# A change to a kernel

A Trainium2 kernel in raw Bass. Each change is traced through the code before it is run; then its result is given, and at the end why.

## The inputs

From the reference program:

~~~python
D_MODEL = 1024
BATCH = 1
SEQ = 512
DEPTH = 1
MEM_LEN = 256
RMS_EPS = 1e-6
RW_HEADS = 8
RW_HEAD_DIM = 64
RW_WIDTH = RW_HEADS * RW_HEAD_DIM
DECAY_LORA = 64
AAA_LORA = 64
LNX_EPS = 64e-5
L2_EPS = 1e-12
SW_HEADS = 8
SW_KV_HEADS = 2
SW_GROUP = SW_HEADS // SW_KV_HEADS
SW_HEAD_DIM = 64
SW_WIDTH = SW_HEADS * SW_HEAD_DIM
SW_KV_WIDTH = SW_KV_HEADS * SW_HEAD_DIM
WINDOW = 128
BLOCK = 128
ROPE_THETA = 10000.0
NEG_INF = -1e30
X_HEADS = 4
X_HEAD_DIM = 128
X_WIDTH = X_HEADS * X_HEAD_DIM
N_BRANCHES = 3
IN_SPLITS = (RW_WIDTH, RW_WIDTH, RW_WIDTH, DECAY_LORA, AAA_LORA, RW_WIDTH,
             SW_WIDTH, SW_KV_WIDTH, SW_KV_WIDTH, SW_WIDTH,
             X_WIDTH, X_WIDTH,
             N_BRANCHES * D_MODEL)
IN_WIDTH = sum(IN_SPLITS)
N_MEM = 256
A_HEADS = 8
HEAD_DIM = 64
A_WIDTH = A_HEADS * HEAD_DIM
IDX_HEADS = 4
IDX_DIM = 64
TOPK_MAX = 256
Q_BLOCK = 128
B_GROUPS = 8
B_WIDTH = D_MODEL - A_WIDTH
CONV_B_WIDTH = 31
MIX_WIDTH = A_WIDTH + B_WIDTH
D_FF = 2816
def setup_inputs(seed=0):
    out = dict(first_inputs(seed))
    for name, value in second_inputs(seed + 1).items():
        if name != "x":
            out[name + "_2"] = value
    return out
def setup_inputs(seed=0):
    import zlib
    import numpy as np
    out = dict(_drawn_inputs(seed))
    spreads = {}
    factors = {'mem_norm_g': 8.0,
     'w2': 3.443,
     'a0': 2.819,
     'k_k': 3.345,
     'lnx_g': 2.698,
     'lnx_b': 8.0,
     'q_norm_g': 8.0,
     'k_norm_g': 8.0,
     'sinks': 8.0,
     'xq_norm_g': 8.0,
     'xk_norm_g': 8.0,
     'norm_mix_g_2': 3.431,
     'conv_b_b_2': 3.574,
     'ln_b_g_2': 5.698,
     'ln_b_b_2': 7.142,
     'norm_cross_g_2': 8.0,
     'norm_mem_g_2': 8.0,
     'norm_ffn_g_2': 3.988,
     'ffn_conv_b_2': 6.032,
     'norm_final_g_2': 2.952}
    for name, (base, spread) in spreads.items():
        noise = np.random.default_rng([zlib.crc32(name.encode()), seed]).standard_normal(out[name].shape)
        drawn = base * np.exp(spread * noise) if base else spread * noise
        out[name] = __import__('jax').numpy.asarray(drawn.astype(out[name].dtype))
    for name, factor in factors.items():
        out[name] = (out[name] * factor).astype(out[name].dtype)
    return out
~~~

## The kernel

This version passes the check below. Parts that the changes do not touch are left out, as marked.

~~~python
import math
from contextlib import ExitStack
import numpy as np
import concourse.bass as bass
from concourse import mybir
P = 128
T = 512
NT = T // P
D = 1024
KD = D // P
M = 256
HD = 64
C = 64
# ... lines 14 to 26 left out
COLS = {}
# ... lines 28 to 73 left out
    after = np.where(col > row, MASKED, 0.0)
# ... lines 75 to 78 left out
class Signal:
    def __init__(self, sem):
        self.sem, self.n = sem, 0
    def inc(self, ins):
        ins.then_inc(self.sem, 1)
        self.n += 1
def build(nc, xt, memt, mem2t, weights, cols_d, cst_d, wa2_d, pos_d, pos2_d, out_d):
# ... lines 86 to 90 left out
    ADD, SUB, MUL, MAX, MIN = ALU.add, ALU.subtract, ALU.mult, ALU.max, ALU.min
    with ExitStack() as ctx:
        def sb(name, shape, dt=f32):
            return ctx.enter_context(nc.sbuf_tensor(name, shape, dt))
        def signal(name):
            return Signal(ctx.enter_context(nc.semaphore(name)))
# ... lines 97 to 103 left out
        sq = sb("sq", [P, 4, T])
        tmp = sb("tmp", [P, 4, T])
# ... lines 106 to 121 left out
        kk, bb = take(4, T), take(4, T)
# ... lines 123 to 138 left out
        gexp = sb("gexp", [P, 4, 8])
        end_attn = top[0]
        top[0] = arena2
        bT, kT, vT = take(T), take(T), take(T)
        aT = take(8, P)
        RB = take(8, P)
        RK = tmp[:, 1:4:2, :]
        AK = take(8, C)
        WU = take(8, P)
        pair_of_chunks = WU.rearrange("p a b -> p (a b)")
        AB, XX = (pair_of_chunks[:, i * 8 * C:(i + 1) * 8 * C].rearrange("p (a b) -> p a b", a=8) for i in range(2))
        XT, YT = take(8, C), take(8, C)
        ML = take(2, 8, C)
# ... lines 152 to 157 stand in the diff
        gn_sq = arena[:, arena2:arena2 + 4 * T].rearrange("p (a b) -> p a b", a=4)
        rwy = memq
# ... lines 160 to 199 left out
        def set_sums(name, n):
# ... lines 201 to 206 left out
            else:
                at = wsum8[:, n % 2]
# ... lines 209 to 218 left out
        def con(name, i=0, n=P):
            o, m = CST[name]
            return cst[:, o + i * n:o + (i + 1) * n]
        def tok(t, n=P):
            return slice(t * n, (t + 1) * n)
# ... lines 224 to 229 left out
        v_done, v_read = signal("vbank_done"), signal("vbank_read")
        a_done, a_read = signal("abank_done"), signal("abank_read")
        o_done, o_read = signal("obank_done"), signal("obank_read")
# ... lines 233 to 237 left out
        lora_ready, decay_ready, exps_ready, head_done, rk_ready = (signal(n) for n in (
            "lora_ready", "decay_ready", "exps_ready", "head_done", "rk_ready"))
# ... lines 240 to 250 stand in the diff
        rel_ready, rel_used = signal("rel_ready"), signal("rel_used")
        tap_ready, tap_added, squares_ready = signal("tap_ready"), signal("tap_added"), signal("conv_squares_ready")
# ... lines 253 to 275 left out
        GATES = (4, 5, 0, 1, 2, 3, 6, 7)
# ... lines 277 to 283 left out
        GATE_SETS = len(GATES)
        GATE_PAIRS = 7 + 2 + 2
# ... lines 286 to 309 left out
        FILL1 = stage_groups("attention fill", "gates")
        CROSSKV = [(who, n or KD) for who, n in stage_groups("cross kv", "conv norm")]
        GATED = [("dve", 4), ("dve", 4), ("dve", 4), ("act", 2), ("dve", 4), ("dve", 4)] * GATE_SETS
# ... lines 313 to 341 left out
        CHUNKS = []
# ... lines 343 to 362 left out
        for g, (_, n) in enumerate(groups):
# ... lines 364 to 371 left out
        for m, (_, a, b, at) in enumerate(CHUNKS):
# ... lines 373 to 429 left out
        def sparse_jobs():
            jobs = []
            for b in range(NT):
# ... lines 433 to 435 left out
                for p0 in range(0, 4, n):
                    for u_ in range(2):
# ... lines 438 to 441 left out
                        jobs.append((nk, HD ** -0.5, score, mask, None, pv,
                                     lambda o, rows=rows, n=n: o[rows, 0:n * P].rearrange("p (i t) -> p i t", i=n),
# ... lines 444 to 468 left out
        SCALED_BY_POOL = (6, 7)
        MEM_ORDER = (4, 5, 6, 7, 0, 1, 2, 3)
        v_of_jobs = []
        P_BEFORE = 8 + 16
        O_BEFORE = P_BEFORE + (2 + 2 * 5 + 2) * NT
        KK_AT = 8
        KK_TILES = {9: (0, 1, 2), 10: (3,)}
        TANH_AT = (11, 17, 20, 23)
        KEYS_AT = (13, 18, 21, 24)
# ... lines 478 to 488 left out
        SIDE = {"b": lambda b, i: b, "i": lambda b, i: i % 2, "s": lambda b, i: b ^ (i % 2)}
        CROSSED = ("b", "i", "b", "i", "s", "b")
        TURNED = ("s", "s", "s", "b", "i")
        def place(kind, b, i):
            return {"b": 4 * b + i, "i": 4 * (i % 2) + 2 * (i // 2) + b, "s": 4 * (b ^ (i % 2)) + i}[kind]
        def head_at(kind, at):
            return [(b, i) for b in range(2) for i in range(4) if place(kind, b, i) == at][0]
        block = ctx.enter_context(nc.Block())
        @block.tensor
        def _(pe):
            mm = nc.tensor.matmul
# ... lines 500 to 688 left out
            def fill(work, pairs=1):
                for _ in range(pairs):
                    next(work, None)
# ... lines 692 to 726 left out
            def take_bank(kind):
                b0, done, read = rings[kind]
                n = state[kind]
                state[kind] += 1
                if n >= 2:
                    pe.wait_ge(read.sem, n - 1)
                return bank[b0 + n % 2]
            def take_pair(kind):
                _, _, read = rings[kind]
                n = state[kind]
                state[kind] += 2
                if n:
                    pe.wait_ge(read.sem, n)
                return {"v": vpair, "a": apair, "o": opair}[kind]
            def norm_sums(ones, norms, tiles, n=T, first=0):
                for i in range(norms):
                    o = take_bank("a")
                    for c in range(tiles):
                        state["sq"] += 1
                        pe.wait_ge(sq_ready.sem, state["sq"])
# ... lines 747 to 875 left out
            inject[KK_AT].append(lambda: norm_sums(con("head_ones"), 4, 1))
            pe.wait_ge(wa2_in.sem, 16)
            attention(memory_jobs() + window_jobs(), work, inject=inject, first=8)
            finish(work)
# ... lines 880 to 994 stand in the diff
                    mm(ov, WU[:, at, HD:P], RB[:, at, :], start=True, stop=False)
                    last = mm(ov, vT[:, tok(hd, HD)], RK[:, hd % 2, tok(i)], start=False, stop=True)
                v_done.inc(last)
                pe.wait_ge(tm_ready.sem, 4 * (t + 1))
                o = take_pair("o")
                last = [None, None]
                for i in range(4):
                    for c in range(2):
# ... lines 1003 to 1008 stand in the diff
                for i in range(4):
                    for c in range(2):
                        cr = slice(64 * c, 64 * c + 64)
                        for hd, _, p0, at in heads[2 * i:2 * i + 2]:
                            mm(o[p0:p0 + 64, c, tok(i, HD)], bT[cr, tok(hd, HD)], WU[cr, at, HD:P], start=True, stop=False)
# ... lines 1014 to 1048 stand in the diff
                single("v", con("head_ones"), rwy[:, i, :])
                fill(last_fill)
            fill(last_fill)
            pe.wait_ge(v_read.sem, state["v"])
# ... lines 1053 to 1070 left out
            pe.wait_ge(v_read.sem, state["v"])
            pe.wait_ge(o_read.sem, state["o"])
# ... lines 1073 to 1120 left out
            pe.wait_ge(o_read.sem, state["o"])
            pe.wait_ge(v_read.sem, state["v"])
# ... lines 1123 to 1157 left out
            fast_stage("cross o", oc, lambda: pe.wait_ge(o_read.sem, state["o"] - 2), lambda: pe.wait_ge(o_read.sem, state["o"]))
# ... lines 1159 to 1243 left out
        def _(act):
# ... lines 1245 to 1255 left out
            def do(ins, sig=act_chain):
                sig.inc(ins)
                act.wait_ge(sig.sem, sig.n)
# ... lines 1259 to 1266 left out
            def a_in():
                st["a"] += 1
                act.wait_ge(a_done.sem, st["a"])
                return bank[4 + (st["a"] - 1) % 2]
# ... lines 1271 to 1296 left out
            def silu_in(dst):
                o = dense_in()
                n = st["th"]
                if n >= 2:
                    act.wait_ge(silu_done.sem, n - 1)
# ... lines 1302 to 1321 left out
            def read_through(reading, stage_, pairs):
                while reading["done"] < through(stage_, pairs):
                    if stage_[reading["done"]][0] == "act":
                        reading["todo"].pop(0)()
                    reading["done"] += 1
            def attention(jobs, stage_=(), todo=(), fills=even_fills, before={}, first=99, outputs=False):
# ... lines 1328 to 1331 left out
                for i in range(n + 3 if outputs else n + 2):
# ... lines 1333 to 1348 left out
                    if i < n:
# ... lines 1350 to 1355 left out
                        if mask is None:
                            act.wait_ge(v_done.sem, v_of[i] + 1)
# ... lines 1358 to 1364 left out
                    if 2 <= i <= n + 1:
# ... lines 1366 to 1368 left out
                        if outputs and i >= 4:
                            act.wait_ge(o_done.sem, o_base + i - 3 + paired_with(i - 4, first))
                        elif st["pt"] > 2:
                            act.wait_ge(o_done.sem, st["pt"] - 2 + (i >= 4 and paired_with(i - 4, first)))
# ... lines 1373 to 1376 left out
                    for j in taken_in(i + 1, n, first) if outputs else ():
                        view, dst = jobs[j][6:8]
                        st["o"] += 1
                        act.wait_ge(o_done.sem, st["o"] + paired_with(j, first))
                        do_at(fn(dst, view(bank[6 + (st["o"] - 1) % 2]), ACT.Copy), o_read, st["o"])
                read_through(reading, stage_, 4 * len(stage_))
            def a_read_inc(n=1):
                act.sem_inc(a_read.sem, n)
                a_read.n += n
            def a_pair():
                st["a"] += 2
                act.wait_ge(a_done.sem, st["a"])
                return apair
            def token_rows(dst):
                do(fn(dst, a_in()[:, :], ACT.Copy), tm_ready)
                a_read_inc()
            def crossed(dst, src):
                do(fn(dst[:, 0:4], src[:, :, 0], ACT.Copy))
                do(fn(dst[0:64, 4:8], src[64:128, :, 1], ACT.Copy))
                do(fn(dst[64:128, 4:8], src[0:64, :, 1], ACT.Copy), tm_ready)
# ... lines 1397 to 1430 left out
            def silu_of(n):
                if n >= 2:
                    act.wait_ge(silu_done.sem, n - 1)
# ... lines 1434 to 1484 left out
            act.wait_ge(head_done.sem, 4)
# ... lines 1486 to 1516 stand in the diff
            norms([rwy[:, i, :] for i in range(4)], 1, 1.0 / HD, col("eps_lnx"))
            bufs["lo"] = sq
# ... lines 1519 to 1664 left out
        def _(dve):
# ... lines 1666 to 1675 left out
            def do(ins, sig=dve_chain):
                sig.inc(ins)
                dve.wait_ge(sig.sem, sig.n)
            def signal_now(sig):
                dve.sem_inc(sig.sem, 1)
                sig.n += 1
            def tt(out, a, b, op, sig=dve_chain):
                do(V.tensor_tensor(out, a, b, op), sig)
# ... lines 1684 to 1689 left out
            def copy(out, a, sig=dve_chain):
                do(V.tensor_copy(out, a), sig)
            def v_in(later=0):
                st["v"] += 1
                dve.wait_ge(v_done.sem, st["v"] + later)
                return bank[2 + (st["v"] - 1) % 2]
# ... lines 1696 to 1700 left out
            def read_through(reading, stage_, pairs):
                while reading["done"] < through(stage_, pairs):
                    f = reading["todo"].pop(0)
                    if f is not None:
                        f()
                    reading["done"] += 1
# ... lines 1707 to 1797 left out
            def attention(jobs, stage_=(), todo=(), fills=even_fills, after={}, first=99, outputs=True, later={}):
# ... lines 1799 to 1823 left out
                for i in range(n + 4):
# ... lines 1825 to 1845 left out
                    for j in taken_in(i, n, first):
# ... lines 1847 to 1852 left out
                        dve.wait_ge(o_done.sem, st["o"] + paired_with(j, first))
# ... lines 1854 to 1908 left out
            def fast_weights(name, n, parts=range(4)):
                g = start[name] + n * (6 if name == "gates" else 1)
                if n >= 2 and name != "gates":
                    dve.wait_ge(dense_done.sem, g - 1)
                a, b = (panel(group_panel(g) + i) for i in range(2))
                a11, a12, a21, a22 = a[:, 0:4], a[:, 4:8], b[:, 0:4], b[:, 4:8]
                out = [o.rearrange("p (a b) -> p a b", a=4) for o in set_sums(name, n)]
                for i in parts:
                    l, r_, op = ((a21, a22, ADD), (out[0], a11, SUB), (a11, a21, SUB), (a12, out[1], SUB))[i]
                    tt(out[i], l, r_, op, wsum_ready)
# ... lines 1919 to 2019 left out
            after[12] = lambda: dve.wait_ge(silu_done.sem, 8)
            shifted(0)
            dve.wait_ge(silu_done.sem, 4)
# ... lines 2023 to 2039 left out
            def last_quarter():
                a, _ = halves_of(dense_in())
# ... lines 2042 to 2049 stand in the diff
                j = GATES[n // 2 * 2 + i]
                o = dense_in()
# ... lines 2052 to 2054 left out
            reading = {"done": 0, "todo": [f for n in range(GATE_SETS) for f in (
                first_quarter, second_quarter, third_quarter, last_quarter,
                lambda n=n: gated(n, 0), lambda n=n: gated(n, 1))]}
            def v_pair():
                st["v"] += 2
                dve.wait_ge(v_done.sem, st["v"])
                return vpair
            def o_pair():
                st["o"] += 2
                dve.wait_ge(o_done.sem, st["o"])
                return opair
            def each_head(name, n, i=0):
                return con(name, i, n).unsqueeze(1).broadcast_to([P, 8, n])
            def by_bank(a):
                return a.rearrange("p (b i) t -> p b i t", b=2)
            def mask_by_bank(name, i=0):
# ... lines 2071 to 2124 stand in the diff
                o = v_in()
# ... lines 2126 to 2152 stand in the diff
            for i in range(4):
                o = v_in()
                stt(rwy[:, i, :], o[:, :], -1.0 / HD, rwy[:, i, :], MUL, ADD, v_read)
# ... lines 2156 to 2173 left out
            def fast_operand(src, k, n=1):
                def part(k_, late):
                    return src[:, k_:k_ + n, late * HT:late * HT + HT]
                ks = slice(k % 4, k % 4 + n)
                t1, t2, t3, t4 = (t[:, ks] for t in t_of)
# ... lines 2179 to 2479 left out
        def _(pool):
            G = nc.gpsimd
            def do(ins, sig=pool_chain):
                sig.inc(ins)
                pool.wait_ge(sig.sem, sig.n)
            dst = [y[:, n] for y in (yc, yb, ya) for n in range(4)]
            for n in range(12):
                pool.wait_ge(th_ready.sem, n + 1)
                if n < 4:
                    do(G.tensor_scalar(thz[:, n % 2], thz[:, n % 2], 0.5, 0.5, MUL, ADD))
                else:
# ... lines 2491 to 2504 stand in the diff
            pool.dma_start(mem2_raw, mem2t).then_inc(mem2_in.sem, 16)
# ... lines 2506 to 2597 left out
    for name, src in (("q_g", "q_norm_g"), ("k_g", "k_norm_g")):
# ... lines 2599 to 2628 left out
~~~

## The check

Each version is built for the chip and then run in the instruction-level simulator with its race detector on. The run must end, and the outputs must be finite and agree with the reference within bounds. A version can fail by a data race, a semaphore race, a deadlock, NaN or inf, wrong values, a read of memory that it has not written, or a refusal by the build. The simulator fills memory that was never written with NaN and refuses most reads of bytes that still belong to an earlier tile.

## Change 1, to the kernel above

~~~diff
--- before.py
+++ after.py
@@ -152,6 +152,15 @@
         MT, NN = take(2, 4 * HD), take(2, 4 * HD)
         St = cst[:, CST["restart"][0]:CST["restart"][0] + 8 * HD].rearrange("p (a b) -> p a b", a=2)
         late = take(2, T)
+        def four(a):
+            return a.rearrange("p (b i t) -> p b i t", b=2, i=4)
+        def heads_of(a):
+            return a.rearrange("p b (i t) -> p b i t", i=4)
+        first_tile = [b_.rearrange("p (b i) t -> p b i t", b=2) for b_ in (AB, XX, XT, YT)]
+        second_tile = [[four(a) for a in (sq[:, 2], sq[:, 3], late[:, 0], late[:, 1])],
+                       [heads_of(a[:, i:i + 2, 0:2 * P]) for a in (kk, bb) for i in (0, 2)]]
+        AB_, XX_, XT_, YT_ = ([[first_tile[n], second_tile[p_][n]] for p_ in range(2)] for n in range(4))
+        ML_ = [ML[:, i].rearrange("p (b i) t -> p b i t", b=2) for i in range(2)]
         gate_sums, gate_out = take(4, T), take(2, T)
         top[0] = max(top[0], end_attn)
         partial = [sq[:, 0], sq[:, 1], sq[:, 2], sq[:, 3], trig[:, 0], trig[:, 1], late[:, 0], late[:, 1]]
@@ -240,11 +249,13 @@
         th_ready, silu_done = signal("th_ready"), signal("silu_done")
         rope_done = signal("rope_done")
         bias_ready, exp_done, p_ready, pt_ready = (signal(n) for n in ("bias_ready", "exp_done", "p_ready", "pt_ready"))
-        tm_ready, gram_ready, ml_ready, ml_free, wu_ready, state_ready, y_ready = (signal(n) for n in (
-            "tm_ready", "gram_ready", "ml_ready", "ml_free", "wu_ready", "state_ready", "y_ready"))
+        tm_ready, ml_ready, wu_ready, state_ready, y_ready = (signal(n) for n in (
+            "tm_ready", "ml_ready", "wu_ready", "state_ready", "y_ready"))
         xx_ready, xt_ready = signal("first_xx_ready"), signal("xt_ready")
         xx_next = signal("xx_of_next_level_ready")
         mn_ready, av_ready = signal("mn_ready"), signal("av_ready")
+        ab_ready, ak_ready, rkb_ready, rb_ready = (signal(n) for n in (
+            "strict_gram_ready", "ak_gram_ready", "rk_gram_ready", "rb_gram_ready"))
         lnx_ready = signal("lnx_ready")
         merged_ready = signal("merged_ready")
         block1_done, glu_ready, glu_used, u_ready = (signal(n) for n in ("block1_done", "glu_ready", "glu_used", "u_ready"))
@@ -880,115 +891,89 @@
             ybs, ycs = ([y[:, c, :] for c in range(4)] for y in (yb, yc))
             work = gate_stream(ybs, ycs)
             gates_from = state["o"]
-            n_ml = 0
             pe.wait_ge(head_done.sem, 4)
             heads = [(2 * i + b, i, 64 * b, 4 * b + i) for i in range(4) for b in range(2)]
-            for t in range(NT):
-                def gram(o, lhs, rhs):
-                    last = [None, None]
-                    for hd, i, p0, _ in heads:
-                        last[hd % 2] = mm(o[:, hd % 2, tok(i)], lhs[p0:p0 + 64, i, tok(t)], rhs[p0:p0 + 64, i, tok(t)],
-                                          start=True, stop=True)
-                    return last
-                def chunk_gram(o, slot_, lhs, rhs):
-                    last = [None, None]
-                    for hd, i, p0, _ in heads:
-                        at = (4 * slot_ + i) * C
+            def gram(t, o, lhs, rhs):
+                last = [None, None]
+                for hd, i, p0, _ in heads:
+                    last[hd % 2] = mm(o[:, hd % 2, tok(i)], lhs[p0:p0 + 64, i, tok(t)], rhs[p0:p0 + 64, i, tok(t)],
+                                      start=True, stop=True)
+                return last
+            def chunk_gram(t, o, slot_, lhs, rhs):
+                last = [None, None]
+                for hd, i, p0, _ in heads:
+                    at = (4 * slot_ + i) * C
+                    for c in range(2):
+                        cols_ = tok(2 * t + c, C)
+                        last[hd % 2] = mm(o[64 * c:64 * c + 64, hd % 2, at:at + C], lhs[p0:p0 + 64, i, cols_],
+                                          rhs[p0:p0 + 64, i, cols_], start=True, stop=True)
+                return last
+            def crossed_gram(t, o, lhs, rhs):
+                for hd, i, p0, _ in heads:
+                    if hd % 2:
                         for c in range(2):
                             cols_ = tok(2 * t + c, C)
-                            last[hd % 2] = mm(o[64 * c:64 * c + 64, hd % 2, at:at + C], lhs[p0:p0 + 64, i, cols_],
-                                              rhs[p0:p0 + 64, i, cols_], start=True, stop=True)
-                    return last
-                def crossed_gram(o, lhs, rhs):
-                    for hd, i, p0, _ in heads:
-                        if hd % 2:
-                            for c in range(2):
-                                cols_ = tok(2 * t + c, C)
-                                last = mm(o[64 - 64 * c:128 - 64 * c, 1, (4 + i) * C:(5 + i) * C], lhs[p0:p0 + 64, i, cols_],
-                                          rhs[p0:p0 + 64, i, cols_], start=True, stop=True)
-                    return last
-                def quad_products(o, banks, lhs, rhs, rows_in, rows_out, n=C):
-                    last = [None, None]
-                    for q in range(4):
-                        for c in range(2):
-                            for side in range(2):
-                                b, i = head_at(banks, 4 * side + q)
-                                k0, m0 = (64 * (c ^ (SIDE[rows](b, i) if rows else 0)) for rows in (rows_in, rows_out))
-                                last[side] = mm(o[m0:m0 + 64, side, q * n:(q + 1) * n], lhs(b, i)[k0:k0 + 64, :],
-                                                rhs(b, i)[k0:k0 + 64, :], start=True, stop=True)
-                    return last
-                def of(buf, kind="b"):
-                    return lambda b, i: buf[:, place(kind, b, i), :]
-                def transposed(src):
-                    o = take_bank("a")
-                    for i in range(4):
-                        last = nc.tensor.transpose(o[:, tok(i)], src[:, i, tok(t)], con("ident"))
-                    a_done.inc(last)
+                            last = mm(o[64 - 64 * c:128 - 64 * c, 1, (4 + i) * C:(5 + i) * C], lhs[p0:p0 + 64, i, cols_],
+                                      rhs[p0:p0 + 64, i, cols_], start=True, stop=True)
+                return last
+            def quad_products(o, banks, lhs, rhs, rows_in, rows_out, n=C, slot_=0):
+                last = [None, None]
+                for q in range(4):
+                    at = 4 * slot_ * C + q * n
+                    for c in range(2):
+                        for side in range(2):
+                            b, i = head_at(banks, 4 * side + q)
+                            k0, m0 = (64 * (c ^ (SIDE[rows](b, i) if rows else 0)) for rows in (rows_in, rows_out))
+                            last[side] = mm(o[m0:m0 + 64, side, at:at + n], lhs(b, i)[k0:k0 + 64, :],
+                                            rhs(b, i)[k0:k0 + 64, :], start=True, stop=True)
+                return last
+            def of(buf, kind="b"):
+                return lambda b, i: buf[:, place(kind, b, i), :]
+            def head(buf, kind="b"):
+                return lambda b, i: buf[:, place(kind, b, i) // 4, place(kind, b, i) % 4, :]
+            def transposed(t, src):
+                o = take_bank("a")
+                for i in range(4):
+                    last = nc.tensor.transpose(o[:, tok(i)], src[:, i, tok(t)], con("ident"))
+                a_done.inc(last)
+            def inverse_grams(t):
+                o = take_pair("v")
+                v_done.inc(chunk_gram(t, o, 0, bb, kk)[0])
+                v_done.inc(crossed_gram(t, o, bb, kk))
                 o = take_pair("o")
-                for last in gram(o, bb, r):
-                    o_done.inc(last)
+                last = chunk_gram(t, o, 0, kk, bb)
+                if t % 2 == 0:
+                    last = chunk_gram(t, o, 1, k, kk)
+                for ins in last:
+                    o_done.inc(ins)
+            def rb_gram(t):
+                o = take_pair("o")
+                for ins in gram(t, o, bb, r):
+                    o_done.inc(ins)
+            def rk_gram(t):
                 o = take_pair("v")
-                v_done.inc(chunk_gram(o, 0, bb, kk)[0])
-                v_done.inc(crossed_gram(o, bb, kk))
-                if t == 0:
-                    pe.wait_ge(o_read.sem, gates_from)
-                fill(work, 4)
-                o = take_pair("v")
-                chunk_gram(o, 0, kk, bb)
-                for last in chunk_gram(o, 1, k, kk):
-                    v_done.inc(last)
-                transposed(kk)
-                transposed(v)
-                fill(work, 4)
-                for l in range(1, 6):
-                    n_ml += 1
-                    rows, next_rows, turned = CROSSED[l - 1], CROSSED[l], TURNED[l - 1]
-                    xx_kind, xt_kind = (CROSSED[l - 2], TURNED[l - 2]) if l > 1 else ("b", "b")
-                    pe.wait_ge(ml_ready.sem, n_ml)
-                    if l == 1:
-                        pe.wait_ge(xx_ready.sem, t + 1)
-                    else:
-                        pe.wait_ge(xx_next.sem, 4 * t + l - 1)
-                    if l == 2:
-                        pe.wait_ge(gram_ready.sem, 3 * t + 2)
-                        pe.wait_ge(tm_ready.sem, 4 * t + 2)
-                        o = take_pair("a")
-                        for last in quad_products(o, "b", of(AK), lambda b, i: vT[:, tok(2 * i + b, HD)], None, "b"):
-                            a_done.inc(last)
-                    o = take_pair("v")
-                    for last in quad_products(o, rows, of(ML[:, n_ml % 2]), of(XX, xx_kind), None, rows):
-                        v_done.inc(last)
-                    fill(work, 2 if l < 5 else 4)
-                    pe.wait_ge(y_ready.sem, n_ml)
-                    pe.wait_ge(xt_ready.sem, n_ml + t)
-                    if l < 5:
-                        o = take_pair("a")
-                        for last in quad_products(o, rows, of(XT, xt_kind), of(YT, rows), rows, None):
-                            a_done.inc(last)
-                    o = take_pair("o")
-                    for last in quad_products(o, turned, of(YT, rows), of(XT, xt_kind), rows, next_rows):
-                        o_done.inc(last)
-                    if l < 5:
-                        fill(work, 2)
-                        if l in (2, 3):
-                            transposed(bb if l == 2 else k)
-                    else:
-                        o = take_pair("v")
-                        for last in gram(o, k, r):
-                            v_done.inc(last)
-                fill(work, 4)
-                pe.wait_ge(xt_ready.sem, n_ml + t + 1)
+                for ins in gram(t, o, k, r):
+                    v_done.inc(ins)
+            def keys_by_values(t):
+                pe.wait_ge(ak_ready.sem, t + 1)
+                pe.wait_ge(tm_ready.sem, 4 * t + 2)
+                o = take_pair("a")
+                for ins in quad_products(o, "b", of(AK), lambda b, i: vT[:, tok(2 * i + b, HD)], None, "b"):
+                    a_done.inc(ins)
+            def weighted(t):
+                pe.wait_ge(xt_ready.sem, 12 * (t // 2) + 11 + t % 2)
                 pe.wait_ge(av_ready.sem, t + 1)
                 o = take_pair("a")
-                for last in quad_products(o, "b", of(XT, TURNED[4]), of(aT), "b", None, P):
-                    a_done.inc(last)
-                fill(work, 4)
+                for ins in quad_products(o, "b", head(XT_[t // 2][t % 2], TURNED[4]), of(aT), "b", None, P):
+                    a_done.inc(ins)
+            def outputs_and_states(t):
                 pe.wait_ge(wu_ready.sem, t + 1)
-                pe.wait_ge(gram_ready.sem, 3 * t + 3)
+                pe.wait_ge(rb_ready.sem, t + 1)
                 o = take_bank("v")
                 for hd, i, p0, at in heads:
                     last = mm(o[p0:p0 + 64, tok(i)], WU[:, at, 0:HD], RB[:, at, :], start=True, stop=True)
                 v_done.inc(last)
+                pe.wait_ge(rkb_ready.sem, t + 1)
                 o = take_bank("v")
                 for hd, i, p0, at in heads:
                     ov = o[p0:p0 + 64, tok(i)]
@@ -1003,6 +988,8 @@
                         cr = slice(64 * c, 64 * c + 64)
                         for hd, _, p0, at in heads[2 * i:2 * i + 2]:
                             last[c] = mm(o[p0:p0 + 64, c, tok(i, HD)], WU[cr, at, 0:HD], bT[cr, tok(hd, HD)], start=True, stop=True)
+                if t % 2 == 0:
+                    last = chunk_gram(t + 1, o, 1, k, kk)
                 for ins in last:
                     o_done.inc(ins)
                 o = take_pair("v")
@@ -1014,35 +1001,102 @@
                             last[c] = mm(o[p0:p0 + 64, c, tok(i, HD)], kT[cr, tok(hd, HD)], vT[cr, tok(hd, HD)], start=False, stop=True)
                 for ins in last:
                     v_done.inc(ins)
-                fill(work, 4 if 0 < t < NT - 1 else 8)
-                pe.wait_ge(mn_ready.sem, t + 1)
-                if t == NT - 1:
+            def state_products(cc):
+                pe.wait_ge(state_ready.sem, cc)
+                s = St[:, cc % 2]
+                o = take_bank("v")
+                for hd in range(8):
+                    i, p0 = hd // 2, 64 * (hd % 2)
+                    last = mm(o[p0:p0 + 64, i * C:(i + 1) * C], s[p0:p0 + 64, i * HD:(i + 1) * HD],
+                              r[p0:p0 + 64, i, tok(cc, C)], start=True, stop=True)
+                v_done.inc(last)
+                if cc < 7:
+                    o = take_bank("v")
+                    for hd in range(8):
+                        i, p0 = hd // 2, 64 * (hd % 2)
+                        last = mm(o[p0:p0 + 64, i * HD:(i + 1) * HD], MT[p0:p0 + 64, cc % 2, i * HD:(i + 1) * HD],
+                                  s[p0:p0 + 64, i * HD:(i + 1) * HD], start=True, stop=True)
+                    v_done.inc(last)
+            for p in range(NT // 2):
+                t0, t1 = 2 * p, 2 * p + 1
+                inverse_grams(t0)
+                if p == 0:
+                    pe.wait_ge(o_read.sem, gates_from)
+                fill(work, 8)
+                inverse_grams(t1)
+                transposed(t0, kk)
+                transposed(t0, v)
+                fill(work, 8)
+                for l in range(1, 6):
+                    rows, next_rows, turned = CROSSED[l - 1], CROSSED[l], TURNED[l - 1]
+                    xx_kind, xt_kind = (CROSSED[l - 2], TURNED[l - 2]) if l > 1 else ("b", "b")
+                    if l == 1:
+                        rb_gram(t0)
+                    if l == 2:
+                        keys_by_values(t0)
+                    o = take_pair("v")
+                    for i in range(2):
+                        pe.wait_ge(ml_ready.sem, 10 * p + 2 * (l - 1) + i + 1)
+                        if l == 1:
+                            pe.wait_ge(xx_ready.sem, 2 * p + i + 1)
+                        else:
+                            pe.wait_ge(xx_next.sem, 8 * p + 2 * (l - 2) + i + 1)
+                        last = quad_products(o, rows, head(ML_[i]), head(XX_[p][i], xx_kind), None, rows, slot_=i)
+                    for ins in last:
+                        v_done.inc(ins)
+                    fill(work, 4)
+                    if l < 5:
+                        o = take_pair("a")
+                        for i in range(2):
+                            pe.wait_ge(y_ready.sem, 10 * p + 2 * (l - 1) + i + 1)
+                            pe.wait_ge(xt_ready.sem, 12 * p + 2 * (l - 1) + i + 1)
+                            last = quad_products(o, rows, head(XT_[p][i], xt_kind), head(YT_[p][i], rows), rows, None, slot_=i)
+                        for ins in last:
+                            a_done.inc(ins)
+                    o = take_pair("o")
+                    for i in range(2):
+                        pe.wait_ge(y_ready.sem, 10 * p + 2 * (l - 1) + i + 1)
+                        pe.wait_ge(xt_ready.sem, 12 * p + 2 * (l - 1) + i + 1)
+                        last = quad_products(o, turned, head(YT_[p][i], rows), head(XT_[p][i], xt_kind), rows, next_rows, slot_=i)
+                    for ins in last:
+                        o_done.inc(ins)
+                    if l == 5:
+                        rk_gram(t0)
+                    fill(work, 4)
+                    if l in (2, 3):
+                        transposed(t0, bb if l == 2 else k)
+                weighted(t0)
+                fill(work, 4)
+                outputs_and_states(t0)
+                transposed(t1, kk)
+                transposed(t1, v)
+                fill(work, 8)
+                transposed(t1, bb)
+                transposed(t1, k)
+                pe.wait_ge(mn_ready.sem, t0 + 1)
+                if t0:
+                    state_products(2 * t0)
+                rb_gram(t1)
+                keys_by_values(t1)
+                fill(work, 4)
+                state_products(2 * t0 + 1)
+                fill(work, 4)
+                rk_gram(t1)
+                weighted(t1)
+                fill(work, 4)
+                outputs_and_states(t1)
+                fill(work, 4)
+                if p:
                     finish(work)
                     last_fill = plain_sets("gates a", 4)
                     pe.wait_ge(o_read.sem, state["o"])
-                for c in range(2):
-                    cc = 2 * t + c
-                    if cc == 0:
-                        continue
-                    if cc == 7:
-                        fill(last_fill)
-                    pe.wait_ge(state_ready.sem, cc)
-                    s = St[:, cc % 2]
-                    o = take_bank("v")
-                    for hd in range(8):
-                        i, p0 = hd // 2, 64 * (hd % 2)
-                        last = mm(o[p0:p0 + 64, i * C:(i + 1) * C], s[p0:p0 + 64, i * HD:(i + 1) * HD],
-                                  r[p0:p0 + 64, i, tok(cc, C)], start=True, stop=True)
-                    v_done.inc(last)
-                    if cc < 7:
-                        o = take_bank("v")
-                        for hd in range(8):
-                            i, p0 = hd // 2, 64 * (hd % 2)
-                            last = mm(o[p0:p0 + 64, i * HD:(i + 1) * HD], MT[p0:p0 + 64, c, i * HD:(i + 1) * HD],
-                                      s[p0:p0 + 64, i * HD:(i + 1) * HD], start=True, stop=True)
-                        v_done.inc(last)
-                    if c == 0 and t < NT - 1:
-                        fill(work, 4)
+                pe.wait_ge(mn_ready.sem, t1 + 1)
+                state_products(2 * t1)
+                if p:
+                    fill(last_fill)
+                else:
+                    fill(work, 4)
+                state_products(2 * t1 + 1)
             fill(last_fill)
             for i in range(4):
                 pe.wait_ge(lnx_ready.sem, 1)
@@ -1486,31 +1540,46 @@
             act.wait_ge(silu_done.sem, 12)
             reading = {"done": 0, "todo": [gate] * GATE_SETS}
             act.wait_ge(o_read.sem, 24)
-            for t in range(NT):
-                read_through(reading, GATED, 2 * GATE_PAIRS * t)
+            def keys_and_values(t):
                 if t:
                     act.wait_ge(mn_ready.sem, t)
-                o = a_in()
-                crossed(aT[:, :, 0:HD], o[:, :].rearrange("p (i b d) -> p i b d", i=4, b=2))
+                crossed(aT[:, :, 0:HD], a_in()[:, :].rearrange("p (i b d) -> p i b d", i=4, b=2))
                 a_read_inc()
                 token_rows(vT)
+            def weighted_values():
+                o = a_pair()
+                do(fn(aT.rearrange("p (b i) d -> p b i d", b=2)[:, :, :, HD:P],
+                      o[:, :, 0:4 * HD].rearrange("p b (i d) -> p b i d", i=4), ACT.Copy), av_ready)
+                a_read_inc(2)
+            def weights_out():
+                o = a_pair()
+                do(fn(WU.rearrange("p (b i) d -> p b (i d)", b=2), o[:, :, :], ACT.Copy), wu_ready)
+                a_read_inc(2)
+            for p in range(NT // 2):
+                u0 = 44 * p
+                keys_and_values(2 * p)
+                read_through(reading, GATED, u0 + 8)
                 for l in range(1, 6):
                     if l == 2:
-                        o = a_pair()
-                        do(fn(aT.rearrange("p (b i) d -> p b i d", b=2)[:, :, :, HD:P],
-                              o[:, :, 0:4 * HD].rearrange("p b (i d) -> p b i d", i=4), ACT.Copy), av_ready)
-                        a_read_inc(2)
+                        weighted_values()
                     if l < 5:
                         o = a_pair()
-                        do(fn(XX.rearrange("p (b i) t -> p b (i t)", b=2), o[:, :, 0:4 * C], ACT.Copy), xx_next)
+                        for i in range(2):
+                            do(fn(XX_[p][i], heads_of(o[:, :, 4 * i * C:4 * (i + 1) * C]), ACT.Copy), xx_next)
                         a_read_inc(2)
                     if l in (2, 3):
                         token_rows(bT if l == 2 else kT)
-                    read_through(reading, GATED, 2 * (GATE_PAIRS * t + 1 + l) + 1)
-                o = a_pair()
-                do(fn(WU.rearrange("p (b i) d -> p b (i d)", b=2), o[:, :, :], ACT.Copy), wu_ready)
-                a_read_inc(2)
-                read_through(reading, GATED, 2 * (GATE_PAIRS * t + 7))
+                    read_through(reading, GATED, u0 + 8 + 4 * l)
+                weights_out()
+                read_through(reading, GATED, u0 + 30)
+                keys_and_values(2 * p + 1)
+                token_rows(bT)
+                token_rows(kT)
+                read_through(reading, GATED, u0 + 34)
+                weighted_values()
+                read_through(reading, GATED, u0 + 38)
+                weights_out()
+                read_through(reading, GATED, u0 + 42)
             read_through(reading, GATED, GATE_PAIRS * GATE_SETS)
             act.wait_ge(lnx_ready.sem, 5)
             bufs["lo"] = gn_sq
@@ -2042,8 +2111,6 @@
                 tt(c12, c12, a, ADD, dense_dve)
                 signal_now(gate_summed)
                 n_set[0] += 1
-                if n_set[0] % 2 == 0 and n_set[0] < GATE_SETS:
-                    fast_weights("gates", n_set[0])
             n_set = [0]
             def gated(n, i):
                 dve.wait_ge(gate_th.sem, n + 1)
@@ -2071,54 +2138,43 @@
                 return con(name, i, C).unsqueeze(1).unsqueeze(1).broadcast_to([P, 2, 4, C])
             def chunk_product(o, slot_):
                 return o[:, :, 4 * slot_ * C:4 * (slot_ + 1) * C].rearrange("p b (i t) -> p b i t", i=4)
-            masked = tmp[:, 0].rearrange("p (j t) -> p j t", j=8)
-            fast_weights("gates", 0, (0, 1))
-            for t in range(NT):
-                read_through(reading, GATED, 2 * GATE_PAIRS * t)
+            masked = four(tmp[:, 0])
+            sums_made = [0]
+            def next_sums(n):
+                for _ in range(n):
+                    if sums_made[0] < 4 * min(n_set[0] + 1, GATE_SETS):
+                        fast_weights("gates", sums_made[0] // 4, (sums_made[0] % 4,))
+                        sums_made[0] += 1
+            def take_inverse_grams(p, i):
+                AB, XX, XT = AB_[p][i], XX_[p][i], XT_[p][i]
                 o = v_pair()
-                if t:
-                    dve.wait_ge(ml_ready.sem, 5 * t)
-                tt(by_bank(AB), chunk_product(o, 0), mask_by_bank("strictC"), MUL, gram_ready)
+                if p:
+                    dve.wait_ge(ml_ready.sem, 10 * p)
+                    dve.wait_ge(wu_ready.sem, 2 * p)
+                tt(AB, chunk_product(o, 0), mask_by_bank("strictC"), MUL, ab_ready)
                 for b, part in enumerate((o[:, 0, 0:4 * C], o[:, 1, 4 * C:8 * C])):
-                    tt(masked[:, 4 * b:4 * b + 4], part.rearrange("p (i t) -> p i t", i=4),
+                    tt(masked[:, b], part.rearrange("p (i t) -> p i t", i=4),
                        con("levelT", 0, C).unsqueeze(1).broadcast_to([P, 4, C]), MUL, v_read)
-                if t:
-                    dve.wait_ge(wu_ready.sem, t)
-                tt(XT, masked, each_head("ident64", C), ADD, xt_ready)
+                tt(XT, masked, mask_by_bank("ident64"), ADD, xt_ready)
+                o = o_pair()
+                tt(masked, chunk_product(o, 0), mask_by_bank("level0"), MUL)
+                tt(XX, masked, mask_by_bank("ident64"), ADD, xx_ready)
+                if i == 0:
+                    tt(by_bank(AK), chunk_product(o, 1), mask_by_bank("strictC"), MUL, ak_ready)
+                signal_now(o_read)
+                signal_now(o_read)
+            def take_rb():
+                o = o_pair()
+                tt(RB, o.rearrange("p b (i t) -> p (b i) t", i=4), each_head("inclT", P), MUL, rb_ready)
+                signal_now(o_read)
+                signal_now(o_read)
+            def take_rk():
                 o = v_pair()
-                tt(by_bank(masked), chunk_product(o, 0), mask_by_bank("level0"), MUL)
-                tt(XX, masked, each_head("ident64", C), ADD, xx_ready)
-                tt(by_bank(AK), chunk_product(o, 1), mask_by_bank("strictC"), MUL, gram_ready)
+                tt(RK.rearrange("p b (i t) -> p b i t", i=4), o.rearrange("p b (i t) -> p b i t", i=4),
+                   con("inclT").unsqueeze(1).unsqueeze(1).broadcast_to([P, 2, 4, P]), MUL, rkb_ready)
                 signal_now(v_read)
                 signal_now(v_read)
-                o = o_pair()
-                tt(RB, o.rearrange("p b (i t) -> p (b i) t", i=4), each_head("inclT", P), MUL, o_read)
-                signal_now(o_read)
-                if t == 0:
-                    dve.wait_ge(silu_done.sem, 12)
-                    fast_weights("gates", 0, (2, 3))
-                read_through(reading, GATED, 2 * (GATE_PAIRS * t + 2))
-                for l in range(1, 6):
-                    o = v_pair()
-                    tt(YT.rearrange("p (b i) t -> p b i t", b=2), chunk_product(o, 0),
-                       con("ident64", 0, C).unsqueeze(1).unsqueeze(1).broadcast_to([P, 2, 4, C]), ADD, y_ready)
-                    signal_now(v_read)
-                    signal_now(v_read)
-                    read_through(reading, GATED, 2 * (GATE_PAIRS * t + 1 + l) + (l == 5))
-                    if l in (3, 4):
-                        fast_weights("gates", 2 * t + 1, (0, 1) if l == 3 else (2, 3))
-                    o = o_pair()
-                    copy(XT.rearrange("p (b i) t -> p b (i t)", b=2), o[:, :, 0:4 * C], xt_ready)
-                    signal_now(o_read)
-                    signal_now(o_read)
-                    if l == 5:
-                        o = v_pair()
-                        tt(RK.rearrange("p b (i t) -> p b i t", i=4), o.rearrange("p b (i t) -> p b i t", i=4),
-                           con("inclT").unsqueeze(1).unsqueeze(1).broadcast_to([P, 2, 4, P]), MUL, gram_ready)
-                        signal_now(v_read)
-                        signal_now(v_read)
-                    read_through(reading, GATED, 2 * (GATE_PAIRS * t + 2 + l) - 1)
-                read_through(reading, GATED, 2 * GATE_PAIRS * t + 17)
+            def take_outputs(t):
                 rs = r[:, :, tok(t)]
                 o = v_in()
                 tt(rs, rs, o.rearrange("p (i t) -> p i t", i=4), ADD, v_read)
@@ -2126,27 +2182,81 @@
                 copy(rwy[:, :, tok(t)], o.rearrange("p (i t) -> p i t", i=4), v_read)
                 o = o_pair()
                 tt(MT.rearrange("p c (i d) -> p c i d", i=4), o[:, :, 0:4 * HD].rearrange("p c (i d) -> p c i d", i=4),
-                   con("ident64", 0, HD).unsqueeze(1).unsqueeze(1).broadcast_to([P, 2, 4, HD]), ADD, o_read)
+                   con("ident64", 0, HD).unsqueeze(1).unsqueeze(1).broadcast_to([P, 2, 4, HD]), ADD)
+                if t % 2 == 0:
+                    tt(by_bank(AK), chunk_product(o, 1), mask_by_bank("strictC"), MUL, ak_ready)
+                signal_now(o_read)
                 signal_now(o_read)
                 o = v_pair()
                 copy(NN, o[:, :, 0:4 * HD], v_read)
                 signal_now(v_read)
                 signal_now(mn_ready)
-                read_through(reading, GATED, 2 * GATE_PAIRS * t + (20 if t == NT - 1 else 18))
-                for c in range(2):
-                    cc = 2 * t + c
-                    src = NN[:, c]
-                    if cc:
+            def take_states(cc):
+                c = cc % 2
+                src = NN[:, c]
+                if cc:
+                    o = v_in()
+                    ys = rwy[:, :, tok(cc, C)]
+                    tt(ys, ys, o[:, 0:4 * C].rearrange("p (i t) -> p i t", i=4), ADD, v_read)
+                    if cc < 7:
                         o = v_in()
-                        ys = rwy[:, :, tok(cc, C)]
-                        tt(ys, ys, o[:, 0:4 * C].rearrange("p (i t) -> p i t", i=4), ADD, v_read)
-                        if cc < 7:
-                            o = v_in()
-                            tt(tmp[:, 2, 0:4 * HD], o[:, 0:4 * HD], NN[:, c], ADD, v_read)
-                            src = tmp[:, 2, 0:4 * HD]
-                    if cc < 7:
-                        tt(St[:, (cc + 1) % 2].rearrange("p (i d) -> p i d", i=4), src.rearrange("p (i d) -> p i d", i=4),
-                           gexp[:, :, cc:cc + 1].broadcast_to([P, 4, HD]), MUL, state_ready)
+                        tt(tmp[:, 2, 0:4 * HD], o[:, 0:4 * HD], NN[:, c], ADD, v_read)
+                        src = tmp[:, 2, 0:4 * HD]
+                if cc < 7:
+                    tt(St[:, (cc + 1) % 2].rearrange("p (i d) -> p i d", i=4), src.rearrange("p (i d) -> p i d", i=4),
+                       gexp[:, :, cc:cc + 1].broadcast_to([P, 4, HD]), MUL, state_ready)
+            next_sums(2)
+            for p in range(NT // 2):
+                t0, t1, u0 = 2 * p, 2 * p + 1, 44 * p
+                take_inverse_grams(p, 0)
+                if p == 0:
+                    dve.wait_ge(silu_done.sem, 12)
+                    next_sums(2)
+                read_through(reading, GATED, u0 + 4)
+                take_inverse_grams(p, 1)
+                next_sums(1)
+                for l in range(1, 6):
+                    read_through(reading, GATED, u0 + 4 + 4 * l)
+                    o = v_pair()
+                    for i in range(2):
+                        tt(YT_[p][i], chunk_product(o, i), mask_by_bank("ident64"), ADD, y_ready)
+                    signal_now(v_read)
+                    signal_now(v_read)
+                    if l == 1:
+                        take_rb()
+                    next_sums(1)
+                    read_through(reading, GATED, u0 + 6 + 4 * l)
+                    o = o_pair()
+                    for i in range(2):
+                        copy(XT_[p][i], chunk_product(o, i), xt_ready)
+                    signal_now(o_read)
+                    signal_now(o_read)
+                    if l == 5:
+                        take_rk()
+                    next_sums(1)
+                read_through(reading, GATED, u0 + 28)
+                next_sums(2)
+                read_through(reading, GATED, u0 + 30)
+                take_outputs(t0)
+                next_sums(2)
+                read_through(reading, GATED, u0 + 34)
+                take_states(2 * t0)
+                take_rb()
+                next_sums(2)
+                read_through(reading, GATED, u0 + 36)
+                take_states(2 * t0 + 1)
+                next_sums(2)
+                read_through(reading, GATED, u0 + 38)
+                take_rk()
+                next_sums(2)
+                read_through(reading, GATED, u0 + 40)
+                take_outputs(t1)
+                next_sums(2)
+                read_through(reading, GATED, u0 + 42)
+                take_states(2 * t1)
+                read_through(reading, GATED, u0 + (44 if p == 0 else 42))
+                take_states(2 * t1 + 1)
+                next_sums(2)
             read_through(reading, GATED, GATE_PAIRS * GATE_SETS)
             signal_now(lnx_ready)
             fast_weights("gates a", 0)
@@ -2491,14 +2601,16 @@
                     do(G.tensor_scalar(thz[:, n % 2], thz[:, n % 2], 1.0, None, ADD))
                 do(G.tensor_tensor(dst[n], dst[n], thz[:, n % 2], MUL), silu_done)
             n = 0
-            for t in range(NT):
-                pool.wait_ge(gram_ready.sem, 3 * t + 1)
+            for p in range(NT // 2):
                 for l in range(1, 6):
-                    n += 1
-                    if n > 2:
-                        pool.wait_ge(y_ready.sem, n - 2)
-                    lev = con("levelT", l, C).unsqueeze(1).broadcast_to([P, 8, C])
-                    do(G.tensor_tensor(ML[:, n % 2], AB, lev, MUL), ml_ready)
+                    for i in range(2):
+                        if l == 1:
+                            pool.wait_ge(ab_ready.sem, 2 * p + i + 1)
+                        n += 1
+                        if n > 2:
+                            pool.wait_ge(y_ready.sem, n - 2)
+                        lev = con("levelT", l, C).unsqueeze(1).unsqueeze(1).broadcast_to([P, 2, 4, C])
+                        do(G.tensor_tensor(ML_[i], AB_[p][i], lev, MUL), ml_ready)
             pool.wait_ge(dense_done.sem, start["gates a"])
             pool.wait_ge(lnx_ready.sem, 1)
             pool.dma_start(pos2_raw.bitcast(i32), pos2_d).then_inc(pos2_in.sem, 16)
~~~

### Trace

1. The hunks, in order.
 - Setup: `AB_`, `XX_`, `XT_`, `YT_` name two tiles per pair. Tile 0 keeps the old buffers. Tile 1 uses `sq[:, 2]`, `sq[:, 3]`, `late[:, 0]`, `late[:, 1]` at p=0, and halves of `kk`, `bb` (columns 0:256) at p=1. `ML_[i]` is one slot per tile.
 - Signals: `gram_ready` goes; `ab_ready`, `ak_ready`, `rkb_ready`, `rb_ready` come.
 - TensorE: the tile loop becomes a pair loop, with levels 1 to 5 sharing a bank pair through `slot_`.
 - The `o` pair of `outputs_and_states` also carries the next tile's `AK` gram in columns 256:512.
 - State products become `state_products(cc)`.
 - ScalarE: `keys_and_values`, `weighted_values` and `weights_out` are reordered.
 - VectorE: `last_quarter` no longer makes sums; `next_sums` does. The `take_*` helpers are reordered.
 - GpSimd: the `ML` products alternate between tiles.

2. Shapes. `kk[:, 0:2, 0:256]` is [P,2,256], and `heads_of` makes it [P,2,4,64]. `four(sq[:, 2])` splits 512 into 2x4x64. `head` indexes `place//4, place%4`, the same order as the old flat 4b+i. Slot 1 starts at 4·64=256 and ends at 512 fp32, the bank's end. `weighted` has n=128 and slot 0, so q·128 reaches 512. Every VectorE operation has at most one PSUM input, and the GpSimd products touch SBUF only.

3. v ring order. TensorE per pair: grams t0, grams t1, Y for levels 1..5, `rk_gram(t0)`, outputs t0 (bank, bank, pair), states 2t0 and 2t0+1, `rk_gram(t1)`, outputs t1, states 2t1 and 2t1+1. VectorE takes the same sequence. At cc=0 neither side uses a bank: `if t0:` on one, `if cc:` on the other. At cc=7 each uses one bank.

4. o ring order. TensorE: grams t0, grams t1, `rb_gram(t0)`, XT levels 1..5, outputs t0, `rb_gram(t1)`, outputs t1. VectorE: two inverse grams, `take_rb` after YT at l=1, XT, and so on. VectorE takes YT before RB although RB is issued first; Y needs no o bank, so nothing circles.

5. a ring order. TensorE: kk, v; l=1 XX; l=2 AV, XX, bb; l=3 XX, k; l=4 XX; weighted; then kk, v, bb, k, AV, weighted for t1. ScalarE matches. The counter changes parity after one single transpose, but pairs are read whole before `a_read_inc(2)`, and both sides select the single bank by the same count.

6. Semaphore numbers. `xt_ready` gets 2 from the grams and 10 from the levels. Level l, tile i waits for 12p+2(l-1)+i+1: 1, 2 at l=1, 9, 10 at l=5. `weighted(0)` waits for 11, tile 0's last copy; `weighted(1)` for 12; at p=1, 23 and 24. `y_ready` and `ml_ready` run to 10 per pair, `xx_next` to 8, and l=2 waits for 1 and 2. `tm_ready` is 4 per tile: `crossed` signals only on its third copy. `ak_ready` is 1 from the grams and 2 from `take_outputs(0)`, then 3 and 4; `keys_by_values(t)` waits for t+1.

7. Can GpSimd overwrite `ML_[i]` early? Product n waits for `y_ready` n-2, the preceding level of the same tile. That YT was computed after `v_done` of the whole pair, so TensorE had read the slot. At n=11 it waits for 9, which is again tile 0. `AB` is rewritten at p=1 only after `ml_ready` 10.

8. Is `kk`/`bb` columns 0:256 dead at p=1? Its readers are the grams and the transposes of tiles 0 and 1. `dve.wait_ge(wu_ready.sem, 2 * p)` waits for 2, which follows `weighted(1)`; the Trainium skill says matmuls complete in program order, so every earlier read is complete. Tiles 2 and 3 read columns 256:512. ScalarE writes XX there only after a product of the same pair.

9. Are `sq[:, 2:4]` and `late` free at p=0? `partial` follows `GATES = (4, 5, 0, 1, 2, 3, 6, 7)`, and `gated` picks `n // 2 * 2 + i`. If its unseen lines write `partial[j]`, sets 0..3 touch trig and sq 0, 1, and sets 4..7 touch sq 2, 3 and late, which is p=1. The split matches the choice of buffers. `late` overlays earlier storage, yet tile 1's buffers are first written after `dve.wait_ge(silu_done.sem, 12)`. Older readers of `sq` are in omitted lines.

10. Write after read on the others. `keys_and_values(1)` waits for `mn_ready` 1, set after outputs t0 were consumed, so `aT`, `vT`, `bT`, `kT` and `WU` are free. `RB`, `RK`, `MT` and `AK` are rewritten by VectorE only after it has taken a later TensorE result. `tmp[:, 0]` is masked, 1 and 3 are RK, 2 is state scratch: disjoint. `take_outputs(t1)` changes `r` only after both grams of t1.

11. Accumulation. The extra `chunk_gram(t + 1, o, 1, k, kk)` starts in banks where the M products have already stopped. The skill says a first matmul clears bits and keeps data, so columns 0:256 survive. `last` is replaced by later instructions, so `o_done` still covers all.

12. Fill amounts per pair: 8+8+40+4+8+4+4+4+4=84, then 4 more or `finish`, so 88 units, 44 gate pairs. In gate pairs, TensorE stands at 4, 8, then 8+4(l-1) before Y and 10+4(l-1) before XT, 28 before weighted, then 30, 34, 36, 38, 40, 42, 44. VectorE reads through 4+4l before YT and 6+4l before XT, and then the same stops. Each reading precedes only what TensorE issues after that fill.

13. Could `gated` wait for a tanh that ScalarE cannot reach? Gate 0 ends at 7, reached by ScalarE at u0+8. Gate 1 ends at 18; VectorE needs it at 20, while ScalarE first takes XX and kT of l=3. The k transpose follows the fill to 20, whose bank was freed by VectorE at 18, so it arrives. Gate 2 (29) is read after `weights_out`, by u0+30. Gate 3 (40) is read after t1's `weights_out`, whose product precedes the fill to 40. No cycle.

14. Sums. `next_sums` permits set n only after `last_quarter` of n-1, so no product still reads the old sums. Set 1 starts at 11: two sums exist before the fill to 12, three before the wait that needs 14, four after XT at l=2. Set 2 starts at 22 with three before 24. Set 3 starts at 33 with two before 34 and four before 36. Set 4 has four before p=1. Product order is in omitted lines; the old schedule needed no more than two sums for the first two products. A third product needing the fourth sum would hang at 14; the printed lines show no such need.

15. Weighing. No fault is found in the counts, ring orders or overwrites. The riskiest new access is tile 1's storage in `kk` and `bb`, closed by `dve.wait_ge(wu_ready.sem, 2 * p)`. What remains open is the unseen product order behind `next_sums` and older uses of `sq`. The forecast is a pass, with deadlock as the main alternative.

Verdict before the run: it passes the check (chance of passing: 77 in 100).

### Result

The version deadlocked.

~~~text
DeadlockException: Deadlock detected!
simulate(): machine quiescent with 9 timeline(s) still parked — deadlock:
  Core 0: PE waits for ACT, ACT waits for PE.
  Core 0: PE is stuck at I-4162 (EventSemaphore, just before kernel.py:813): p_ready (Sem147) is 28 and must be >= 29. ACT I-7669 (Activation, kernel.py:1398) would add 1, but comes 7 instructions after I-7657, where ACT is stuck; 27 more instructions would add to it.
  Core 0: ACT is stuck at I-7657 (Activation, kernel.py:1428): obank_done (Sem123) is 70 and must be >= 82. PE I-4175 (Matmult, kernel.py:795) would add 1, but comes 10 instructions after I-4162, where PE is stuck; 29 more instructions would add to it.
  Core 0: SP is stuck at I-13909 (DMACopy, kernel.py:2653): dense_done (Sem116) is 119 and must be >= 120. PE I-4188 (Matmult, kernel.py:538) would add 1, but comes 22 instructions after I-4162, where PE is stuck; 54 more instructions would add to it.
  Core 0: PL is stuck at I-13645 (EventSemaphore, just before kernel.py:2636): scale_ready (Sem183) is 0 and must be >= 1. ACT I-8407 (Activation, kernel.py:1727) would add 1, but comes 427 instructions after I-7657, where ACT is stuck.
  Core 0: DVE is stuck at I-11245 (Reciprocal, kernel.py:1935): exp_done (Sem146) is 29 and must be >= 30. ACT I-7674 (Activation, kernel.py:1416) would add 1, but comes 10 instr
~~~

## Trying a fix

ACT is stuck because `obank_done` is 70 and must be 82; PE, stuck on `p_ready` 29, holds the next increment. The shortfall is twelve. `O_BEFORE` is `P_BEFORE + (2 + 2 * 5 + 2) * NT`, so 24 + 56 = 80 o banks before the later attention. The paired loop issues per pair two inverse grams, two `rb_gram`, five levels and two output pairs: 4 + 4 + 10 + 4 = 22 increments, 44 in all, so 68. The change merged the level products of two tiles and left the constant alone. ACT's base in `attention`, likely `O_BEFORE` through left-out lines, then asks for 80 + 2 where 68 + 2 exist. The repair must give the new count at its definition, which serves every reader; padding the signals would misstate the ring. `P_BEFORE` is unaffected.

~~~diff
--- before.py
+++ after.py
@@ -482,5 +482,5 @@
         v_of_jobs = []
         P_BEFORE = 8 + 16
-        O_BEFORE = P_BEFORE + (2 + 2 * 5 + 2) * NT
+        O_BEFORE = P_BEFORE + (3 * 4 + 2 * 5) * (NT // 2)
         KK_AT = 8
         KK_TILES = {9: (0, 1, 2), 10: (3,)}
~~~

`O_BEFORE` becomes 68, so the wait for 82 becomes a wait for 70, which has been reached, and PE gets its `p_ready`. Both 80 and 68 are even, so bank choice by parity stays. The v total falls from 93 to 65 and the a total from 64 to 48, each keeping its parity. The risk is another stale count in left-out lines, or a race in the later stages that the deadlock hid. Chance of passing: 86 in 100.

The patched version passed the check.

The run bears out the new total: with 68 in `O_BEFORE` the version passes, and this one-line patch was run alone. It was not run on a chip. It cures the fault and gives up nothing of the change. The cause names only the merged level products, which alone take away 20; moving the `inverse_grams` onto this ring adds 8. The lines that read `O_BEFORE` are left out. That it feeds the base follows from the run, in which nothing else differs; that its definition "serves every reader" rests on those lines.

## Why change 1 failed

A wait for at least a count can pass only if that many increments can arrive without the wait having passed first. A base written as a constant must equal the increments that the earlier stages really make: too high a base can leave the wait without enough increments, and too low a base can let it pass too early. The rule comes from the code and the message. Before the change the constant matched the loop it described: 7 o pairs per tile, one for `RB`, five for the levels and one for the outputs. A chip (not run) would hang too: the Trainium skill's page "Debugging Trainium Hangs" names unsatisfiable semaphore waits as a cause of hangs.

The trace in hindsight. Step 4 stopped short. The order it gives for the o ring on TensorE and VectorE is right, but neither it nor step 6, which lists the semaphore numbers, totalled the `o_done` increments, and no step visited `O_BEFORE`, an unchanged line outside the diff. It was assumed that matching producer and consumer orders settle a ring whose count a later stage also takes as a constant. The printed wait on `o_base + i - 3` in ScalarE's `attention` shows that a later stage waits for an absolute count of this ring.

Step 15 was false where it found no fault in the counts. It ranked deadlock second, but tied it to the order behind `next_sums`. Step 14's possible hang there did not occur: the patched version keeps that schedule and runs to the end. Steps 12 and 13 recount correctly.

To carry over. When a change merges or moves products between PSUM rings, total the increments of each ring's semaphore over the stage and compare them with every constant that later absolute waits start from, even constants outside the diff.
